# A change to a kernel

A Trainium2 kernel in raw Bass. Each change is traced through the code before it is run; then its result is given, and at the end why.

## The inputs

From the reference program:

~~~python
D_MODEL = 1024
BATCH = 1
SEQ = 512
DEPTH = 1
GRID_W = 64
ATT_HEADS = 8
ATT_KV_HEADS = 2
ATT_HEAD_DIM = 64
ATT_WIDTH = ATT_HEADS * ATT_HEAD_DIM
ATT_KV_WIDTH = ATT_KV_HEADS * ATT_HEAD_DIM
Q_BLOCK = 128
ROPE_THETA = 10000.0
HG_HEADS = 4
HG_DK = 128
HG_DV = 128
HG_WIDTH_K = HG_HEADS * HG_DK
HG_WIDTH_V = HG_HEADS * HG_DV
HG_CHUNK = 64
N_BRANCH = 2
IN_SPLITS = (ATT_WIDTH, ATT_KV_WIDTH, ATT_KV_WIDTH,
             HG_WIDTH_K, HG_WIDTH_K, HG_WIDTH_K, HG_WIDTH_V, HG_WIDTH_V,
             N_BRANCH * D_MODEL)
IN_WIDTH = sum(IN_SPLITS)
PEER_HEADS = 8
PEER_NKEYS = 128
PEER_N_EXPERTS = PEER_NKEYS * PEER_NKEYS
PEER_DKEY = 256
PEER_TOPK = 16
PEER_TOKEN_BLOCK = 128
PLE_DIM = 256
EPS = 1e-6
DEPTH_2 = 2
MIX_A = D_MODEL // 2
RET_HEADS = 4
RET_HEAD_DIM = (D_MODEL - MIX_A) // RET_HEADS
RET_WIDTH = RET_HEADS * RET_HEAD_DIM
IN_COLS = 2 * MIX_A + 4 * RET_WIDTH
CONV_WIDTH = 31
RET_CHUNK = 128
ROPE_BASE = 10000.0
S5_GROUP = 16
S5_STATE = 64
def setup_inputs(seed=0):
    out = dict(first_inputs(seed))
    for name, value in second_inputs(seed + 1).items():
        if name != "x":
            out[name + "_2"] = value
    return out
def setup_inputs(seed=0):
    import zlib
    import numpy as np
    out = dict(_drawn_inputs(seed))
    spreads = {}
    factors = {'norm_mix': 3.305,
     'q_norm': 8.0,
     'k_norm': 8.0,
     'hg_lb_raw': 6.599,
     'hg_out_norm': 11.364,
     'norm_ffn': 20.522,
     'norm_ple': 200.0,
     'conv_b_2': 8.0,
     'cln_g_2': 48.471,
     'cln_b_2': 200.0,
     's5_lam_re_2': 200.0,
     'norm_g_2': 4.999,
     'ada_b_2': 3.746,
     's5_lam_im_2': 64.0,
     's5_log_step_2': 64.0,
     's5_b_re_2': 64.0,
     's5_b_im_2': 64.0,
     's5_c_re_2': 64.0,
     's5_c_im_2': 64.0,
     's5_d_2': 3.492,
     'w_glu_a_2': 3.038,
     'w_glu_b_2': 8.0}
    for name, (base, spread) in spreads.items():
        noise = np.random.default_rng([zlib.crc32(name.encode()), seed]).standard_normal(out[name].shape)
        drawn = base * np.exp(spread * noise) if base else spread * noise
        out[name] = jnp.asarray(drawn.astype(out[name].dtype))
    for name, factor in factors.items():
        out[name] = (out[name] * factor).astype(out[name].dtype)
    return out
~~~

## The kernel

This version passes the check below. Parts that the changes do not touch are left out, as marked.

~~~python
from contextlib import ExitStack
import numpy as np
import concourse.bass as bass
from concourse import mybir
F32 = mybir.dt.float32
U32 = mybir.dt.uint32
ALU = mybir.AluOpType
ACT = mybir.ActivationFunctionType
AX = mybir.AxisListType
P = 128
S = 512
D = 1024
KT = D // P
TT = S // P
EPS = 1e-6
AH, AKV, AD = 8, 2, 64
GH, GD = 4, 128
GC, GB = 64, 16
NCH, NBL = S // GC, GC // GB
PH, PK, PN, PX = 8, 16, 128, 128 * 128
RH = 4
MA = D // 2
CW = 31
FF = 4 * D
SG, SC, SP = 64, 16, 64
ST = 8
SN = S // ST
SB = 4
# ... lines 29 to 45 left out
CONST_AT = {}
# ... lines 47 to 62 left out
    rot = np.zeros((P, P))
# ... lines 64 to 71 left out
    t["cos_ret"], t["sin_ret"] = (np.tile(f(ang), (2, 1)) for f in (np.cos, np.sin))
    rot = np.zeros((P, P))
# ... lines 74 to 103 left out
    return np.ascontiguousarray(out, dtype=np.float32)
# ... lines 105 to 107 left out
class Steps:
    def __init__(self, eng, sem):
        self.eng, self.sem, self.base, self.n = eng, sem, 0, 0
    def mark(self, ins):
        self.n += 1
        ins.then_inc(self.sem, 1)
    def wait(self, lag=0):
        self.eng.wait_ge(self.sem, self.base + (self.n - lag))
    def __call__(self, ins):
        self.mark(ins)
        self.wait()
    def enter(self, i, per):
        self.start, self.per = self.base + self.n, per
        self.base, self.n = i * per + self.start, 0
    def leave(self, count):
        assert self.n == self.per, (self.n, self.per)
        self.base, self.n = self.start + count * self.per, 0
# ... lines 125 to 127 left out
    def const(self, name):
        at, n = CONST_AT[name]
        return self.dram["consts"][:, at:at + n]
    def col(self, name, at=0, n=None):
        a, k = COL_AT[name]
        return self.cols[:, a + at:a + at + (k - at if n is None else n)]
# ... lines 134 to 137 left out
        self.sems, self.core = [], core
# ... lines 139 to 148 left out
    def sb(self, name, shape, dt=F32):
        return self.ctx.enter_context(self.nc.sbuf_tensor(name + self.tag, shape, dt))
    def ps(self, name, shape):
        return self.ctx.enter_context(self.nc.psum_tensor(name + self.tag, shape, F32))
    def sem(self, name):
        self.sems.append(self.nc.alloc_semaphore(name + self.tag))
        return self.sems[-1]
    def block(self):
        return self.ctx.enter_context(self.nc.Block())
def load_stage(core):
    with Stage(core) as st:
        landed = st.sem("landed")
        block = st.block()
# ... lines 162 to 173 left out
        self.core, self.part, R = core, part, self.RING
        self.c = st.sb("c_row", [P, D])
        self.ring = st.sb("ada_ring", [P, R, self.PER, D])
        self.c_landed, self.silu, self.multiplied, self.added = (st.sem(n) for n in ("c_landed", "silu", "ada_multiplied", "added"))
        self.landed = [st.sem(f"ada_landed{s}") for s in range(R)]
        self.loads = 12 * KT // self.PARTS // self.PER
    def gpsimd(self, pool):
        at = self.part * self.loads * P
# ... lines 182 to 195 left out
        mod = self.core.mod
# ... lines 197 to 210 left out
        scale = mod[:, :].rearrange("p (n c k) -> p n c k", c=3, k=KT)[:, :, 1, :]
# ... lines 212 to 216 left out
def linear(core, w, kt, width, chunks, src, evac, token_major=False, engine="scalar", after=None, beside=None):
# ... lines 218 to 220 left out
        ring = st.sb("ring", [P, 2, kt * width])
        acc = st.ps("acc", [P, 2, 4, 512])
        landed = [st.sem("landed0"), st.sem("landed1")]
        some = min(2, kt)
        part_landed = [st.sem(f"part_landed{i}") for i in range(kt // some)]
        multiplied, slot_free = st.sem("multiplied"), st.sem("slot_free")
        side = beside(core, st) if beside else None
        block = st.block()
# ... lines 229 to 276 left out
            def _(dve):
                with dve.Fori(0, chunks // 2) as i:
                    for s in range(2):
                        dve.wait_ge(slot_free, i * 2 + 1 + s)
                        after(dve, i * 2 + s)
# ... lines 282 to 286 left out
            def _(act):
                if side:
                    side.scalar(act)
                take_out(act)
        else:
            @block.vector
            def _(dve):
                take_out(dve)
def tiles_to(dst, per, func=None, scale=1.0):
    def evac(act, c, j, bank):
        out = dst[:, bass.ds(c * per + j, 1), :].rearrange("p a s -> p (a s)")
        return act.activation(out, bank, func or ACT.Copy, scale=scale)
    return evac
def tokens_to(dst, width):
    def evac(act, c, j, bank):
        return act.activation(dst[:, j, bass.ds(c * width, width)], bank, ACT.Copy)
    return evac
def add_to_x(core, per, gate=None, gate_at=0):
    def evac(dve, c, j, bank):
        x = core.xT[:, bass.ds(c * per + j, 1), :].rearrange("p a s -> p (a s)")
        if gate is None:
            return dve.tensor_tensor(x, bank, x, ALU.add)
        return dve.scalar_tensor_tensor(x, bank, gate[:, bass.ds(c * per + j + gate_at, 1)], x,
                                        ALU.mult, ALU.add)
    return evac
def norm(core, gain, bias=None, out=None):
# ... lines 313 to 315 left out
        sq = st.sb("sq", [P, KT, S])
        rstd = st.sb("rstd", [P, S])
        ms = st.ps("ms", [P, S])
        squared, squared2, summed, v_step, rooted, scaled, scaled2 = (st.sem(n) for n in (
            "squared", "squared2", "summed", "v_step", "rooted", "scaled", "scaled2"))
        block = st.block()
# ... lines 322 to 338 left out
        def _(pe):
            for n in range(KT):
                k = n // 2 + HALF * (n % 2)
                pe.wait_ge(squared2 if n % 2 else squared, n // 2 + 1)
                last = pe.matmul(ms[:, :], core.mats["ones"][:, :], sq[:, k, :], start=(n == 0), stop=(n == KT - 1))
            last.then_inc(summed, 1)
# ... lines 345 to 357 left out
        def _(pool):
            pool.wait_ge(v_step, 2)
            for k in range(MINE, KT):
                pool.tensor_tensor(out[:, k, :], core.xT[:, k, :], rstd[:, :], ALU.mult).then_inc(scaled2, 1)
# ... lines 362 to 364 left out
        cs = st.sb("cs", [P, 2, S])
        kr = st.sb("kr", [P, S])
        qr = st.sb("qr", [P, S])
        sq, xn, a1, a2, rstd = (st.sb(n, [P, S]) for n in ("sq", "xn", "a1", "a2", "rstd"))
# ... lines 369 to 371 left out
        sc = st.ps("sc", [P, 4, S])
        pt = st.ps("pt", [P, 2, S])
        po = st.ps("po", [P, 2, S])
        pn, pr = po[:, 0, :], po[:, 1, :]
        landed, squared, summed, v_step, rooted, normed, turned, rotated = (
            st.sem(n) for n in ("landed", "squared", "summed", "v_step", "rooted", "normed", "turned", "rotated"))
        st_unit = st.sem("unit_step")
        scored, maxed, expd, scaled, transposed, copied, mixed, out_done = (
            st.sem(n) for n in ("scored", "maxed", "expd", "scaled", "transposed", "copied", "mixed", "out_done"))
        block = st.block()
        @block.sync
        def _(sp):
            sp.dma_start(cs[:, 0, :], core.const("cos_att")).then_inc(landed, 16)
            sp.dma_start(cs[:, 1, :], core.const("sin_att")).then_inc(landed, 16)
# ... lines 386 to 422 left out
                def mix(a):
                    pe.wait_ge(copied, j * 8 + (4 * a + 4))
                    for b in range(TT):
                        last = pe.matmul(po[64 * a:64 * a + 64, a, :], v[:, b, 64 * a:64 * a + 64],
                                         probT[:, b, a, :], start=(b == 0), stop=(b == TT - 1))
                    last.then_inc(mixed, 1)
# ... lines 429 to 496 left out
        v_step, maxed, expd, sig, kept, gated = (st.sem(x) for x in ("v_step", "maxed", "expd", "sig", "kept", "gated"))
        block = st.block()
# ... lines 499 to 539 left out
        at = st.sb("at", [P, 2, TT, GC])
        state = st.sb("state", [P, 2, P])
        sq, rstd, on = (st.sb(n, [P, S]) for n in ("sq", "rstd", "on"))
# ... lines 543 to 545 left out
        po = st.ps("po", [P, 2, 512])
# ... lines 547 to 551 left out
        block = st.block()
        ident = core.mats["ident"]
        @block.sync
        def _(sp):
            sp.dma_start(reset[:, :, :], core.const("reset").rearrange("p (d s) -> p d s", d=2)).then_inc(landed, 16)
            sp.dma_start(causal[:, :, :, :], core.const("causal").rearrange("p (d t c) -> p d t c", d=2, t=TT)).then_inc(landed, 16)
# ... lines 558 to 691 left out
        v_step = st.sem("v_step")
        block = st.block()
        @block.vector
        def _(dve):
            step = Steps(dve, v_step)
            step(dve.tensor_tensor(y_att[:, :, :], y_att[:, :, :], gates[:, 0:KT, :], ALU.mult))
            step(dve.tensor_tensor(y_hg[:, :, :], y_hg[:, :, :], gates[:, KT:2 * KT, :], ALU.mult))
            dve.tensor_tensor(m[:, :, :], y_att[:, :, :], y_hg[:, :, :], ALU.add)
# ... lines 700 to 735 left out
def peer_scores(core, qT, h_tm, scores):
    with Stage(core) as st:
# ... lines 738 to 740 left out
        landed, transposed, copied, scored, taken = (st.sem(n) for n in ("landed", "transposed", "copied", "scored", "taken"))
        block = st.block()
        @block.sync
        def _(sp):
            sp.dma_start(keys[:, :, :], core.dram["sub_keys"].rearrange("p (h n) -> p h n", n=PN)).then_inc(landed, 16)
# ... lines 746 to 770 left out
        def _(act):
            for n in range(2 * TT):
                act.wait_ge(transposed, n + 1)
                act.activation(h_tm[:, n // 2, (n % 2) * 512:(n % 2 + 1) * 512], pt[:, n % 4, :], ACT.Copy).then_inc(copied, 1)
        @block.vector
        def _(dve):
            for n in range(4 * TT):
                dve.wait_ge(scored, n + 1)
                dve.tensor_copy(scores[:, 2 * n:2 * n + 2, :, :],
                                pq[:, n % 4, :].rearrange("p (h q n) -> p h q n", q=2, n=PN)).then_inc(taken, 1)
            dve.memset(scores[:, UNITS:UNITS + 1, :, :], 0.0)
def peer_experts(core, h_tm, scores, y_tm):
    G = PK // 2
    with Stage(core) as st:
        iota = st.sb("iota", [P, PK])
        sc, rest = st.sb("sc", [P, 2, PN]), st.sb("rest", [P, 2, PN])
# ... lines 787 to 791 left out
        part = st.sb("part", [P, 2, PK], U32)
# ... lines 793 to 802 left out
        po = st.ps("po", [P, D])
# ... lines 804 to 809 left out
        block = st.block()
        @block.sync
        def _(sp):
            sp.dma_start(iota[:, :], core.const("iota16")).then_inc(landed, 16)
# ... lines 814 to 899 left out
        def _(act):
# ... lines 901 to 904 left out
            with act.Fori(0, TT) as t:
                with act.Fori(0, PH // 2) as hh:
                    for par in range(2):
                        unit = t * PH + hh * 2 + par
                        for g in range(2):
# ... lines 910 to 912 left out
                            for s in range(G):
                                act.wait_ge(v_free, unit * PK + (G * g + s + 1))
                                act.activation(diag[:, g, s, :], core.mats["ident"][:, :], ACT.Copy,
                                               scale=wt[:, g, s:s + 1]).then_inc(diag_ready, 1)
# ... lines 917 to 943 left out
        block = st.block()
        @block.tensor
        def _(pe):
            for k in range(KT):
                for t in range(TT):
                    last = pe.transpose(pt[:, k, t * P:(t + 1) * P], y_tm[:, t, k * P:(k + 1) * P], core.mats["ident"][:, :])
                last.then_inc(transposed, 1)
        @block.vector
        def _(dve):
            for k in range(KT):
                dve.wait_ge(transposed, k + 1)
                dve.tensor_tensor(core.xT[:, k, :], pt[:, k, :], core.xT[:, k, :], ALU.add)
# ... lines 956 to 968 left out
def ple(core):
    norm(core, core.col("norm_ple"))
    with Stage(core) as st:
        pT = st.sb("pT", [P, 2, S])
        gate = st.sb("gate", [P, KT, S])
        proj = st.sb("proj", [P, KT, S])
        with Stage(core) as st2:
            landed = st2.sem("landed")
            block = st2.block()
            @block.sync
            def _(sp):
                sp.dma_start(pT[:, :, :], core.dram["pT"].rearrange("p (k s) -> p k s", k=2)).then_inc(landed, 16)
                sp.wait_ge(landed, 16)
        linear(core, core.dram["w_ple_gate"], KT, 512, 2, core.hT, tiles_to(gate, 4, ACT.Sigmoid))
        linear(core, core.dram["w_ple_proj"], 2, 512, 2, pT, tiles_to(proj, 4))
        with Stage(core) as st2:
            v_step = st2.sem("v_step")
            block = st2.block()
            @block.vector
            def _(dve):
                step = Steps(dve, v_step)
                step(dve.tensor_tensor(gate[:, :, :], gate[:, :, :], proj[:, :, :], ALU.mult))
                dve.tensor_tensor(core.xT[:, :, :], core.xT[:, :, :], gate[:, :, :], ALU.add)
def modulated_norm(core, which):
    norm(core, core.gain[:, which * KT:(which + 1) * KT], bias=core.mod[:, 3 * KT * which:3 * KT * which + KT])
def gate_col(which):
    return 3 * KT * which + 2 * KT
def feed_forward(core, layer, beside=None):
# ... lines 997 to 1004 left out
def deep_linear(core, w, src, gate, gate_at, beside=None):
    slices = FF // D
    with Stage(core) as st:
        ring = st.sb("ring", [P, 2, KT * 512])
        acc = st.ps("acc", [P, 4, S])
        landed = [st.sem("landed0"), st.sem("landed1")]
        part_landed = [st.sem(f"part_landed{i}") for i in range(KT // 2)]
        multiplied, added = st.sem("multiplied"), st.sem("added")
        load, scalar, vector = beside(core, st) if beside else (None, None, None)
        block = st.block()
# ... lines 1015 to 1018 left out
        def _(sp):
            for i, sem in enumerate(part_landed):
                part = slice(i * 1024, (i + 1) * 1024)
                sp.dma_start(ring[:, 0, part], w[0:P, part]).then_inc(sem, 16)
            sp.dma_start(ring[:, 1, :], w[P:2 * P, :]).then_inc(landed[1], 16)
            with sp.Fori(1, slices) as i:
                for s in range(2):
                    sp.wait_ge(multiplied, i * 2 - 1 + s)
                    sp.dma_start(ring[:, s, :], w[bass.ds((i * 2 + s) * P, P), :]).then_inc(landed[s], 16)
        @block.tensor
        def _(pe):
# ... lines 1030 to 1037 left out
            for i, sem in enumerate(part_landed):
# ... lines 1039 to 1043 left out
            for half in range(2):
                if half:
                    pe.wait_ge(landed[0], 32)
                    pe.wait_ge(added, 1)
                    multiply(0)
                for n in range(1, slices):
                    pe.wait_ge(landed[n % 2], half * 32 + (n // 2 + n % 2) * 16)
                    multiply(n)
        @block.vector
        def _(dve):
            if beside:
                vector(dve)
            take = add_to_x(core, 4, gate, gate_at)
            with dve.Fori(0, 2) as half:
                dve.wait_ge(multiplied, half * 4 + 4)
# ... lines 1059 to 1210 stand in the diff
        v = st.sb("v", [P, TT, RH * P])
# ... lines 1212 to 1225 stand in the diff
PI_SAFE = 3.1415925
TURN_HI = 6.28125
TURN_MID = float(np.float32(TWO_PI - TURN_HI))
TURN_LO = TWO_PI - TURN_HI - TURN_MID
def reduced(dve, step, x, turns, exact=True):
    step(dve.tensor_scalar(turns, x, 1.0 / TWO_PI, ROUND, ALU.mult, ALU.add))
    step(dve.tensor_scalar(turns, turns, ROUND, None, ALU.subtract))
    for part in (TURN_HI, TURN_MID, TURN_LO) if exact else (TURN_HI, TURN_MID):
        step(dve.scalar_tensor_tensor(x, turns, -part, x, ALU.mult, ALU.add))
def angles(dve, step, sin_of, cos_of):
# ... lines 1236 to 1238 left out
    step(dve.tensor_scalar(cos_of, cos_of, -1.0, np.pi / 2, ALU.mult, ALU.add))
def s5_powers(core, st, p):
    N = 2 * SG
# ... lines 1242 to 1246 left out
    cs = st.sb("cs", [P, 2, N])
# ... lines 1248 to 1250 left out
    landed, v_step, ready, done = (st.sem(n) for n in ("k_landed", "powers_step", "powers_ready", "powers_done"))
    li = core.col("s5_li")
    def load(pool):
        pool.dma_start(sign[:, :], core.const("sign")).then_inc(landed, 16)
        for i, name in enumerate(("power_b", "power_c")):
            pool.dma_start(k[:, i, :, :], core.const(name).rearrange("p (n t) -> p n t", t=ST)).then_inc(landed, 16)
    def scalar(act):
        act.activation(dt[:, :], core.col("s5_step"), ACT.Exp).then_inc(done, 1)
# ... lines 1259 to 1261 left out
        act.activation(cs[:, :, :], cs[:, :, :], ACT.Sin).then_inc(done, 1)
# ... lines 1263 to 1269 left out
        step = Steps(dve, v_step)
# ... lines 1271 to 1324 left out
def s5_to_chunks(core, h2, u):
    with Stage(core) as st:
        p1 = st.ps("p1", [P, 4, 512])
        p2 = st.ps("p2", [P, 4, 512])
        turned, copied, turned2, copied2 = (st.sem(n) for n in ("turned", "copied", "turned2", "copied2"))
        block = st.block()
        ident = core.mats["ident"]
        @block.tensor
        def _(pe):
            for n in range(2 * ST):
                t, half = divmod(n, 2)
                if n >= 4:
                    pe.wait_ge(copied, n - 3)
                for k in range(4):
                    last = pe.transpose(p1[0:SN, n % 4, k * P:(k + 1) * P], core.hT[:, half * 4 + k, t::ST], ident[:, :])
                last.then_inc(turned, 1)
            pe.wait_ge(copied, 2 * ST)
# ... lines 1342 to 1348 left out
        def _(act):
            for n in range(2 * ST):
                t, half = divmod(n, 2)
                act.wait_ge(turned, n + 1)
                act.activation(h2[0:SN, half * 32:(half + 1) * 32, t * SC:(t + 1) * SC],
                               p1[0:SN, n % 4, :].rearrange("p (g c) -> p g c", c=SC), ACT.Copy).then_inc(copied, 1)
            for n in range(SG // 8):
                act.wait_ge(turned2, n + 1)
                act.activation(u[:, n * 8:(n + 1) * 8, :], p2[:, n % 4, :].rearrange("p (g c) -> p g c", c=SN),
                               ACT.Copy).then_inc(copied2, 1)
def s5_scan(core, h2, u, pb, pc, r8, th8):
    GDN = 2 * SB
    ROUNDS = SG // SB
    TAPS = 2 * ST - 1
    N = SB * SN
    with Stage(core) as st:
# ... lines 1365 to 1374 left out
        th, turns, cosT, sinT, decay = (st.sb(n, [P, GDN, SN]) for n in ("th", "turns", "cosT", "sinT", "decay"))
        tp = st.sb("tp", [P, GDN, TAPS, SC])
        x1 = st.sb("x1", [P, 2, SB * (SB + 1) * SC])
        taps = st.sb("taps", [SB * SC, TAPS * SC])
# ... lines 1379 to 1394 left out
        landed = [st.sem(f"landed{par}") for par in range(2)]
        block = st.block()
# ... lines 1397 to 1508 left out
        def _(act):
            def prepare(n, par, first=False):
# ... lines 1511 to 1514 left out
                act.activation(x1[:, :, :].rearrange("p d (g c) -> p d g c", c=(SB + 1) * SC)[:, :, :, 0:SC],
                               bc[:, par, 2, :, :].rearrange("p (d g) c -> p d g c", d=2), ACT.Copy,
                               scale=sign[:, 1:2]).then_inc(x1_made, 1)
# ... lines 1518 to 1532 left out
                act.activation(cosT[:, :, :], turns[:, :, :], ACT.Sin, scale=-1.0, bias=quarter[:, 0:1]).then_inc(sined, 1)
            act.wait_ge(fixed, 80)
            act.wait_ge(v_step, 4)
            prepare_all(act, prepare)
        @block.tensor
        def _(pe):
            ident = core.mats["ident"]
            def turn(n):
                pe.wait_ge(powers, n * 2 + 2)
                for half in range(2):
                    t0 = 0 if half == 0 else ST - 1
                    for q in range(SB):
                        last = pe.transpose(pA[:, half, q * P:(q + 1) * P], tp[:, half * SB + q, t0:t0 + ST, :], ident[:, :])
                    last.then_inc(w1_turned, 1)
# ... lines 1547 to 1597 left out
def s5_from_chunks(core, z, zT):
    with Stage(core) as st:
        zt = st.sb("zt", [SN, ST, D])
        pt = st.ps("pt", [P, 4, 512])
        turned, copied, activated = (st.sem(n) for n in ("turned", "copied", "activated"))
        block = st.block()
        @block.scalar
        def _(act):
            for t in range(ST):
                act.activation(zt[0:SN, t, :].rearrange("p (g c) -> p g c", c=SC), z[0:SN, :, t * SC:(t + 1) * SC],
                               ACT.Gelu_apprx_tanh).then_inc(activated, 1)
        @block.tensor
        def _(pe):
            pe.wait_ge(activated, ST)
            for k in range(KT):
                if k >= 4:
                    pe.wait_ge(copied, k - 3)
# ... lines 1615 to 1617 left out
                last.then_inc(turned, 1)
        @block.vector
        def _(dve):
            for k in range(KT):
                dve.wait_ge(turned, k + 1)
                dve.tensor_copy(zT[:, k, :].rearrange("p (c t) -> p t c", t=ST),
                                pt[:, k % 4, :].rearrange("p (t c) -> p t c", c=SN)).then_inc(copied, 1)
def second_mixer1(core, p):
# ... lines 1626 to 1633 left out
    with Stage(core) as st:
        gate = st.sb("gate", [P, KT, S])
# ... lines 1636 to 1638 left out
        with Stage(core) as st2:
            v_step = st2.sem("v_step")
            block = st2.block()
            @block.vector
            def _(dve):
                step = Steps(dve, v_step)
                step(dve.tensor_tensor(gate[:, :, :], gate[:, :, :], lin[:, :, :], ALU.mult))
                at = gate_col(2)
                for k in range(KT):
                    dve.scalar_tensor_tensor(core.xT[:, k, :], gate[:, k, :], core.mod[:, at + k:at + k + 1],
                                             core.xT[:, k, :], ALU.mult, ALU.add)
def feed_forward_and_s5(core):
    with Stage(core) as st:
        p = Powers(st)
        feed_forward(core, 0, lambda core, st: s5_powers(core, st, p))
        second_mixer1(core, p)
def final_norm(core):
    norm(core, core.col("norm_f"), out=core.xT)
def lay_out_more(f, d):
    d["w_peer"] = by_chunks(f["peer_wq"][0], 512)
    d["sub_keys"] = f["peer_subkeys"][0].reshape(2 * PH, PN, P).transpose(2, 0, 1).reshape(P, -1)
    d["peer_u"], d["peer_v"] = f["peer_u"][0], f["peer_v"][0]
    d["pT"] = by_chunks(f["p"][0, 0].T, S)
    d["w_ple_gate"] = by_chunks(f["ple_gate"][0], 512)
    d["w_ple_proj"] = by_chunks(f["ple_proj"][0], 512)
# ... lines 1664 to 1674 stand in the diff
        w = f["w_fc2_2"][i].reshape(FF // D, D, 2, 512)
        d[f"w_fc2_{i}"] = np.concatenate([by_chunks(w[k, :, n], 512) for n in range(2) for k in range(FF // D)])
    d["w_glu_a"], d["w_glu_b"] = (by_chunks(f[n][0], 512) for n in ("w_glu_a_2", "w_glu_b_2"))
    d["s5_d"] = f["s5_d_2"]
    b = [f[n][0].transpose(2, 0, 1, 3) for n in ("s5_b_re_2", "s5_b_im_2")]
    c = [f[n][0].transpose(3, 0, 1, 2) for n in ("s5_c_re_2", "s5_c_im_2")]
    four = np.stack([np.concatenate(p, 0) for p in (b, b[::-1], c, c[::-1])], 1)
    d["s5_bc"] = (four.reshape(P, 4, 2, SG // SB, SB, SC).transpose(3, 0, 1, 2, 4, 5).reshape(SG // SB * P, -1))
def build(nc, dram, out):
    core = Core(nc, dram)
    with ExitStack() as ctx:
        def sb(name, shape):
            return ctx.enter_context(nc.sbuf_tensor(name, shape, F32))
        core.xT = sb("xT", [P, KT, S])
        core.hT = sb("hT", [P, KT, S])
        core.cols = sb("cols", [P, N_COLS])
        core.mats = {n: sb(n, [P, P]) for n in ("ident", "ones", "ones64", "rot_att")}
        core.mod, core.gain = sb("mod", [P, 12 * KT]), sb("gain", [P, 4 * KT])
# ... lines 1693 to 1695 left out
        with Stage(core) as st:
# ... lines 1697 to 1699 left out
            def _(sp):
                sp.dma_start(out.rearrange("p (k s) -> p k s", k=KT), core.xT[:, :, :]).then_inc(written, 16)
                sp.wait_ge(written, 16)
def by_chunks(w, width):
    k, n = w.shape
    return np.ascontiguousarray(
        w.reshape(k // P, P, n // width, width).transpose(2, 1, 0, 3).reshape(-1, k // P * width))
def columns(v):
    return v.reshape(-1, P).T
def lay_out(a):
# ... lines 1710 to 1713 left out
    part = [w_in[:, o[i]:o[i + 1]] for i in range(9)]
    pair = np.arange(AH).reshape(2, 4).T.reshape(-1)
# ... lines 1716 to 1753 left out
~~~

## The check

Each version is built for the chip and then run in the instruction-level simulator with its race detector on. The run must end, and the outputs must be finite and agree with the reference within bounds. A version can fail by a data race, a semaphore race, a deadlock, NaN or inf, wrong values, a read of memory that it has not written, or a refusal by the build. The simulator fills memory that was never written with NaN and refuses most reads of bytes that still belong to an earlier tile. The race detector takes semaphore waits and drains, with what follows from them, as order. Queue order serves between TensorE's matmuls and transposes, except in the row-tile case below; on another engine it does not order a compute instruction's write after an earlier compute instruction's read, whatever the distance. It also counts as data races, when nothing orders them, two engines on one PSUM bank and 32-partition quadrant, reads included; two matmuls from different row tiles of one tiling mode into one bank and quadrant; and two Pool instructions in which different Q7 cores both read or both write the same 16 partitions, the cores being counted from each operand's start partition. A wait on an engine's compute instruction covers its earlier compute instructions. Most reads of SBUF or PSUM bytes last written under another tensor's name are refused, padding included.

## Change 1, to the kernel above

~~~diff
--- before.py
+++ after.py
@@ -1059,152 +1059,13 @@
                 for j in range(4):
                     last = take(dve, half, j, acc[:, j, :])
                 last.then_inc(added, 1)
-def conv_and_retention(core, apad, gate, qk, v, conv, o):
-    pad = CW // 2
-    with Stage(core) as st:
-        cs = st.sb("cs", [P, 2, S])
-        rot = st.sb("rot", [P, P])
-        turned_ = st.sb("turned_", [P, 8, S])
-        decay = st.sb("decay", [P, RH, TT, S])
-        w = st.sb("w", [P, 4, S])
-        pr = st.ps("pr", [P, 2, S])
-        sc = st.ps("sc", [P, 2, S])
-        po = st.ps("po", [P, 2, S])
-        landed, v_step, turned, copied, p_step, scored, taken, weighted, mixed, out_done = (st.sem(n) for n in (
-            "landed", "v_step", "turned", "copied", "p_step", "scored", "taken", "weighted", "mixed", "out_done"))
-        block = st.block()
-        @block.sync
-        def _(sp):
-            for dst, name in ((rot[:, :], "rot_ret"), (cs[:, 0, :], "cos_ret"), (cs[:, 1, :], "sin_ret")):
-                sp.dma_start(dst, core.const(name)).then_inc(landed, 16)
-            sp.dma_start(decay[:, :, :, :], core.const("decay").rearrange("p (h t s) -> p h t s", h=RH, t=TT)).then_inc(landed, 16)
-        @block.vector
-        def _(dve):
-            step = Steps(dve, v_step)
-            a = apad[:, :, pad:pad + S]
-            step.mark(dve.memset(apad[:, :, 0:pad], 0.0))
-            step.mark(dve.memset(apad[:, :, pad + S:], 0.0))
-            step(dve.tensor_tensor(a, a, gate[:, :, :], ALU.mult))
-            taps = core.col("conv_w").rearrange("p (j w) -> p j w", w=CW)
-            for j in range(4):
-                step.mark(dve.tensor_scalar(conv[:, j, :], apad[:, j, 0:S], taps[:, j, 0:1],
-                                            core.col("conv_b", j, 1), ALU.mult, ALU.add))
-            with dve.Fori(1, CW) as tap:
-                step.enter(tap - 1, 4)
-                for j in range(4):
-                    step.wait(lag=3)
-                    step.mark(dve.scalar_tensor_tensor(
-                        conv[:, j, :], apad[:, j, bass.ds(tap, S)], taps[:, j, bass.ds(tap, 1)], conv[:, j, :],
-                        ALU.mult, ALU.add))
-                step.leave(CW - 1)
-        @block.tensor
-        def _(pe):
-            pe.wait_ge(landed, 64)
-            for i in range(8):
-                if i >= 2:
-                    pe.wait_ge(copied, i - 1)
-                pe.matmul(pr[:, i % 2, :], rot[:, :], qk[:, i, :], start=True, stop=True).then_inc(turned, 1)
-            pe.wait_ge(p_step, 3)
-            for u in range(RH * TT + 2):
-                if u < RH * TT:
-                    h, m = divmod(u, TT)
-                    if u >= 2:
-                        pe.wait_ge(taken, u - 1)
-                    pe.matmul(sc[:, u % 2, :], qk[:, 4 + h, m * P:(m + 1) * P], qk[:, h, :],
-                              start=True, stop=True).then_inc(scored, 1)
-                if u >= 2:
-                    h, m = divmod(u - 2, TT)
-                    pe.wait_ge(weighted, u - 1)
-                    if m == 0 and h >= 2:
-                        pe.wait_ge(out_done, h - 1)
-                    pe.matmul(po[:, h % 2, :], v[:, m, h * P:(h + 1) * P], w[:, m, :], start=(m == 0),
-                              stop=(m == TT - 1)).then_inc(mixed, 1)
-        @block.scalar
-        def _(act):
-            for i in range(8):
-                act.wait_ge(turned, i + 1)
-                act.activation(turned_[:, i, :], pr[:, i % 2, :], ACT.Copy).then_inc(copied, 1)
-            for u in range(RH * TT + 4):
-                if u < RH * TT:
-                    act.wait_ge(scored, u + 1)
-                    if u >= 4:
-                        act.wait_ge(mixed, u - 3)
-                    act.activation(w[:, u % 4, :], sc[:, u % 2, :], ACT.Copy, scale=P ** -0.5).then_inc(taken, 1)
-                if u >= 7 and u % TT == 3:
-                    h = u // TT - 1
-                    act.wait_ge(mixed, TT * (h + 1))
-                    act.activation(o[:, h, :], po[:, h % 2, :], ACT.Copy).then_inc(out_done, 1)
-        @block.gpsimd
-        def _(pool):
-            step = Steps(pool, p_step)
-            pool.wait_ge(landed, 64)
-            pool.wait_ge(copied, 8)
-            step.mark(pool.tensor_tensor(qk[:, :, :], qk[:, :, :], cs[:, 0, :].unsqueeze(1).to_broadcast([P, 8, S]), ALU.mult))
-            step(pool.tensor_tensor(turned_[:, :, :], turned_[:, :, :], cs[:, 1, :].unsqueeze(1).to_broadcast([P, 8, S]), ALU.mult))
-            step(pool.tensor_tensor(qk[:, :, :], qk[:, :, :], turned_[:, :, :], ALU.add))
-            for u in range(RH * TT):
-                h, m = divmod(u, TT)
-                pool.wait_ge(taken, u + 1)
-                pool.tensor_tensor(w[:, m, :], w[:, m, :], decay[:, h, m, :], ALU.mult).then_inc(weighted, 1)
-def conv_and_retention_norms(core, conv, o, gate, cat):
-    with Stage(core) as st:
-        sq = st.sb("sq", [P, 8, S])
-        mu = st.sb("mu", [P, S])
-        rstd = st.sb("rstd", [P, S])
-        rh = st.sb("rh", [P, RH, S])
-        pm = st.ps("pm", [P, 2, S])
-        ph = st.ps("ph", [P, RH, S])
-        v_step, squared, summed, rooted = (st.sem(n) for n in ("v_step", "squared", "summed", "rooted"))
-        block = st.block()
-        ones = core.mats["ones"]
-        @block.tensor
-        def _(pe):
-            for j in range(4):
-                last = pe.matmul(pm[:, 0, :], ones[:, :], conv[:, j, :], start=(j == 0), stop=(j == 3))
-            last.then_inc(summed, 1)
-            pe.wait_ge(squared, 1)
-            for h in range(RH):
-                last = pe.matmul(ph[:, h, :], ones[:, :], sq[:, 4 + h, :], start=True, stop=True)
-            last.then_inc(summed, 1)
-            pe.wait_ge(squared, 2)
-            for j in range(4):
-                last = pe.matmul(pm[:, 1, :], ones[:, :], sq[:, j, :], start=(j == 0), stop=(j == 3))
-            last.then_inc(summed, 1)
-        @block.scalar
-        def _(act):
-            act.activation(sq[:, 4:8, :], o[:, :, :], ACT.Square).then_inc(squared, 1)
-            act.wait_ge(v_step, 2)
-            act.activation(sq[:, 0:4, :], conv[:, :, :], ACT.Square).then_inc(squared, 1)
-            act.wait_ge(v_step, 3)
-            act.activation(rh[:, :, :], rh[:, :, :], ACT.Sqrt).then_inc(rooted, 1)
-            act.wait_ge(v_step, 4)
-            act.activation(rstd[:, :], rstd[:, :], ACT.Sqrt).then_inc(rooted, 1)
-            act.wait_ge(v_step, 5 + 1 + 2 + 4)
-            for j in range(4):
-                act.activation(cat[:, j, :], conv[:, j, :], ACT.Silu, bias=core.col("cln_b", j, 1))
-        @block.vector
-        def _(dve):
-            step = Steps(dve, v_step)
-            dve.wait_ge(summed, 1)
-            step(dve.tensor_scalar(mu[:, :], pm[:, 0, :], 1.0 / MA, None, ALU.mult))
-            step(dve.tensor_tensor(conv[:, :, :], conv[:, :, :], mu[:, :].unsqueeze(1).to_broadcast([P, 4, S]), ALU.subtract))
-            dve.wait_ge(summed, 2)
-            step(dve.tensor_scalar(rh[:, :, :], ph[:, :, :], 1.0 / P, EPS, ALU.mult, ALU.add))
-            dve.wait_ge(summed, 3)
-            step(dve.tensor_scalar(rstd[:, :], pm[:, 1, :], 1.0 / MA, EPS, ALU.mult, ALU.add))
-            dve.wait_ge(rooted, 1)
-            step(dve.reciprocal(rh[:, :, :], rh[:, :, :]))
-            step(dve.tensor_tensor(o[:, :, :], o[:, :, :], rh[:, :, :], ALU.mult))
-            step(dve.tensor_tensor(cat[:, 4:8, :], o[:, :, :], gate[:, :, :], ALU.mult))
-            dve.wait_ge(rooted, 2)
-            step(dve.reciprocal(rstd[:, :], rstd[:, :]))
-            for j in range(4):
-                step.mark(dve.scalar_tensor_tensor(conv[:, j, :], conv[:, j, :], core.col("cln_g", j, 1), rstd[:, :],
-                                                   ALU.mult, ALU.mult))
+CONV_STEPS = 2 + 2 * (2 + 2 * CW)
 def second_mixer0(core):
     modulated_norm(core, 0)
+    pad = CW // 2
     d = core.dram
     with Stage(core) as st:
+        ring = st.sb("ring", [P, 2, KT * 512])
         apad = st.sb("apad", [P, 4, S + CW - 1])
         agate = st.sb("agate", [P, 4, S])
         qk = st.sb("qk", [P, 8, S])
@@ -1212,14 +1073,283 @@
         g = st.sb("g", [P, 4, S])
         conv = st.sb("conv", [P, 4, S])
         o = st.sb("o", [P, RH, S])
-        linear(core, d["w2_val"], KT, 256, 2, core.hT, tiles_to(apad[:, :, CW // 2:CW // 2 + S], 2))
-        linear(core, d["w2_gate"], KT, 256, 2, core.hT, tiles_to(agate, 2, ACT.Sigmoid))
-        linear(core, d["w2_qk"], KT, 512, 2, core.hT, tiles_to(qk, 4))
-        linear(core, d["w2_v"], KT, 256, 2, core.hT, tokens_to(v, 256), token_major=True)
-        linear(core, d["w2_g"], KT, 256, 2, core.hT, tiles_to(g, 2, ACT.Silu))
-        conv_and_retention(core, apad, agate, qk, v, conv, o)
-        conv_and_retention_norms(core, conv, o, g, core.hT)
-    linear(core, d["w2_out"], KT, 512, 2, core.hT, add_to_x(core, 4, core.mod, gate_col(0)), engine="vector")
+        cs = st.sb("cs", [P, 2, S])
+        rot = st.sb("rot", [P, P])
+        decay = st.sb("decay", [P, RH, TT, S])
+        w = st.sb("w", [P, 4, S])
+        r1, r2 = st.sb("r1", [P, 2, S]), st.sb("r2", [P, 2, S])
+        sq = st.sb("sq", [P, 4, S])
+        mu, rstd, rh = (st.sb(n, [P, S]) for n in ("mu", "rstd", "rh"))
+        acc = st.ps("acc", [P, 3, S])
+        pr = st.ps("pr", [P, 2, S])
+        po = st.ps("po", [P, 2, S])
+        pstat = st.ps("pstat", [P, S])
+        part_landed = [st.sem(f"part_landed{i}") for i in range(4)]
+        w_landed = [st.sem(f"w_landed{s}") for s in range(2)]
+        (tables, made, taken, added, v_step, turned, turn_free, roped, weighted, mixed, summed, stat_free, centred,
+         squared, rooted, a_done, r_done) = (st.sem(n) for n in (
+             "tables", "made", "taken", "added", "v_step", "turned", "turn_free", "roped", "weighted", "mixed", "summed",
+             "stat_free", "centred", "squared", "rooted", "a_done", "r_done"))
+        block = st.block()
+        ones = core.mats["ones"]
+        chunks = [d["w2_va"][i * P:(i + 1) * P, :] for i in range(2)]
+        chunks += [d["w2_qk"][i * P:(i + 1) * P, :] for i in range(2)]
+        chunks += [d["w2_v"][:, :], d["w2_g"][:, :]]
+        chunks += [d["w2_out"][i * P:(i + 1) * P, :] for i in range(2)]
+        @block.sync
+        def _(sp):
+            for i, sem in enumerate(part_landed):
+                part = slice(i * 1024, (i + 1) * 1024)
+                sp.dma_start(ring[:, 0, part], chunks[0][:, part]).then_inc(sem, 16)
+            sp.dma_start(ring[:, 1, :], chunks[1]).then_inc(w_landed[1], 16)
+            for dst, name in ((rot[:, :], "rot_ret"), (cs[:, 0, :], "cos_ret"), (cs[:, 1, :], "sin_ret")):
+                sp.dma_start(dst, core.const(name)).then_inc(tables, 16)
+            for c in range(2, 8):
+                sp.wait_ge(made, 4 * (c - 1))
+                sp.dma_start(ring[:, c % 2, :], chunks[c]).then_inc(w_landed[c % 2], 16)
+                if c == 3:
+                    sp.dma_start(decay[:, :, :, :], core.const("decay").rearrange("p (h t s) -> p h t s", h=RH, t=TT)).then_inc(tables, 16)
+        @block.tensor
+        def _(pe):
+            def at(c, k, j):
+                return ring[:, c % 2, k * 512 + j * P:k * 512 + (j + 1) * P]
+            def bank_free(n):
+                if n >= 27:
+                    pe.wait_ge(added, n - 26)
+                elif n >= 3:
+                    pe.wait_ge(taken, n - 2)
+            def job(n):
+                c, j = divmod(n, 4)
+                if j == 0:
+                    pe.wait_ge(w_landed[c % 2], 16 * (c // 2 + c % 2))
+                bank_free(n)
+                for k in range(KT):
+                    if c == 4:
+                        last = pe.matmul(acc[:, n % 3, :], core.hT[:, k, j * P:(j + 1) * P],
+                                         ring[:, 0, k * 512:(k + 1) * 512], start=(k == 0), stop=(k == KT - 1))
+                    else:
+                        last = pe.matmul(acc[:, n % 3, :], at(c, k, j), core.hT[:, k, :], start=(k == 0), stop=(k == KT - 1))
+                last.then_inc(made, 1)
+            def turn(i):
+                if i >= 2:
+                    pe.wait_ge(turn_free, i - 1)
+                pe.wait_ge(taken, 9 + i)
+                pe.matmul(pr[:, i % 2, :], rot[:, :], qk[:, i, :], start=True, stop=True).then_inc(turned, 1)
+            def score(u):
+                h, m = divmod(u, TT)
+                if u < 2:
+                    pe.wait_ge(turn_free, 7 + u)
+                else:
+                    pe.wait_ge(weighted, u - 1)
+                if m == 0:
+                    pe.wait_ge(roped, 2 * h + 2)
+                pe.matmul(pr[:, u % 2, :], qk[:, 2 * h + 1, m * P:(m + 1) * P], qk[:, 2 * h, :],
+                          start=True, stop=True).then_inc(turned, 1)
+            def mix(u):
+                h, m = divmod(u, TT)
+                pe.wait_ge(weighted, u + 1)
+                if m == 0 and h >= 2:
+                    pe.wait_ge(r_done, h - 1)
+                pe.matmul(po[:, h % 2, :], v[:, m, h * P:(h + 1) * P], w[:, u % 4, :], start=(m == 0),
+                          stop=(m == TT - 1)).then_inc(mixed, 1)
+            def mean():
+                pe.wait_ge(v_step, CONV_STEPS)
+                for j in range(4):
+                    last = pe.matmul(pstat[:, :], ones[:, :], conv[:, j, :], start=(j == 0), stop=(j == 3))
+                last.then_inc(summed, 1)
+            def variance():
+                pe.wait_ge(squared, 4)
+                for j in range(4):
+                    last = pe.matmul(pstat[:, :], ones[:, :], sq[:, j, :], start=(j == 0), stop=(j == 3))
+                last.then_inc(summed, 1)
+            def head(h):
+                pe.wait_ge(squared, 5 + h)
+                pe.wait_ge(stat_free, 2 + h)
+                pe.matmul(pstat[:, :], ones[:, :], sq[:, h, :], start=True, stop=True).then_inc(summed, 1)
+            def out(n, k):
+                src = conv[:, k, :] if k < 4 else o[:, k - 4, :]
+                return pe.matmul(acc[:, n % 3, :], at(n // 4, k, n % 4), src, start=(k == 0), stop=(k == KT - 1))
+            for part, sem in enumerate(part_landed):
+                pe.wait_ge(sem, 16)
+                for j in range(3):
+                    for k in (2 * part, 2 * part + 1):
+                        last = pe.matmul(acc[:, j, :], at(0, k, j), core.hT[:, k, :], start=(k == 0), stop=(k == KT - 1))
+                    if part == 3:
+                        last.then_inc(made, 1)
+            bank_free(3)
+            for k in range(KT):
+                last = pe.matmul(acc[:, 0, :], at(0, k, 3), core.hT[:, k, :], start=(k == 0), stop=(k == KT - 1))
+            last.then_inc(made, 1)
+            for n in range(4, 17):
+                job(n)
+            mean()
+            pe.wait_ge(tables, 64)
+            turn(0)
+            turn(1)
+            job(17)
+            turn(2)
+            turn(3)
+            job(18)
+            variance()
+            turn(4)
+            turn(5)
+            job(19)
+            turn(6)
+            turn(7)
+            job(20)
+            score(0)
+            score(1)
+            job(21)
+            pe.wait_ge(taken, 20)
+            mix(0)
+            score(2)
+            mix(1)
+            score(3)
+            job(22)
+            mix(2)
+            score(4)
+            mix(3)
+            score(5)
+            job(23)
+            for u in range(4, RH * TT):
+                mix(u)
+                if u + 2 < RH * TT:
+                    score(u + 2)
+                if u % TT == 1:
+                    head(u // TT - 1)
+            pe.wait_ge(w_landed[0], 64)
+            pe.wait_ge(a_done, 4)
+            for n in range(24, 27):
+                bank_free(n)
+                for k in range(4):
+                    out(n, k)
+                if n == 25:
+                    head(3)
+            for k in range(4, KT):
+                pe.wait_ge(r_done, k - 3)
+                for n in range(24, 27):
+                    last = out(n, k)
+                    if k == KT - 1:
+                        last.then_inc(made, 1)
+            for n in range(27, 32):
+                if n == 28:
+                    pe.wait_ge(w_landed[1], 64)
+                bank_free(n)
+                for k in range(KT):
+                    last = out(n, k)
+                last.then_inc(made, 1)
+        @block.scalar
+        def _(act):
+            def take(n, dst, func=ACT.Copy):
+                act.wait_ge(made, n + 1)
+                act.activation(dst, acc[:, n % 3, :], func).then_inc(taken, 1)
+            for j in range(4):
+                take(2 * j, apad[:, j, pad:pad + S])
+                take(2 * j + 1, agate[:, j, :], ACT.Sigmoid)
+            for i in range(8):
+                take(8 + i, qk[:, i, :])
+            take(16, v[:, 0, :])
+            act.wait_ge(centred, 1)
+            for j in range(4):
+                act.activation(sq[:, j, :], conv[:, j, :], ACT.Square).then_inc(squared, 1)
+            take(17, v[:, 1, :])
+            take(18, v[:, 2, :])
+            act.wait_ge(stat_free, 2)
+            act.activation(rstd[:, :], rstd[:, :], ACT.Sqrt).then_inc(rooted, 1)
+            take(19, v[:, 3, :])
+            take(20, g[:, 0, :], ACT.Silu)
+            for j in range(4):
+                act.wait_ge(centred, 2 + j)
+                act.activation(conv[:, j, :], conv[:, j, :], ACT.Silu, bias=core.col("cln_b", j, 1)).then_inc(a_done, 1)
+            for j in range(1, 4):
+                take(20 + j, g[:, j, :], ACT.Silu)
+            for h in range(RH):
+                act.wait_ge(mixed, TT * (h + 1))
+                act.activation(sq[:, h, :], po[:, h % 2, :], ACT.Square).then_inc(squared, 1)
+                act.wait_ge(stat_free, 3 + h)
+                act.activation(rh[:, :], rh[:, :], ACT.Sqrt).then_inc(rooted, 1)
+        @block.vector
+        def _(dve):
+            step = Steps(dve, v_step)
+            taps = core.col("conv_w").rearrange("p (j w) -> p j w", w=CW)
+            def convolve(pair):
+                for j in pair:
+                    dve.wait_ge(taken, 2 * j + 2)
+                    a = apad[:, j, pad:pad + S]
+                    step.mark(dve.tensor_tensor(a, a, agate[:, j, :], ALU.mult))
+                step.wait()
+                for j in pair:
+                    step.mark(dve.tensor_scalar(conv[:, j, :], apad[:, j, 0:S], taps[:, j, 0:1],
+                                                core.col("conv_b", j, 1), ALU.mult, ALU.add))
+                for tap in range(1, CW):
+                    for j in pair:
+                        step.wait(lag=1)
+                        step.mark(dve.scalar_tensor_tensor(conv[:, j, :], apad[:, j, tap:tap + S], taps[:, j, tap:tap + 1],
+                                                           conv[:, j, :], ALU.mult, ALU.add))
+            def rope(i):
+                dve.wait_ge(turned, i + 1)
+                if i >= 2:
+                    dve.wait_ge(roped, i - 1)
+                step.mark(dve.tensor_tensor(r1[:, i % 2, :], qk[:, i, :], cs[:, 0, :], ALU.mult))
+                dve.tensor_tensor(r2[:, i % 2, :], pr[:, i % 2, :], cs[:, 1, :], ALU.mult).then_inc(turn_free, 1)
+                step.wait()
+                dve.wait_ge(turn_free, i + 1)
+                dve.tensor_tensor(qk[:, i, :], r1[:, i % 2, :], r2[:, i % 2, :], ALU.add).then_inc(roped, 1)
+            def weigh(u):
+                h, m = divmod(u, TT)
+                dve.wait_ge(turned, 9 + u)
+                if u >= 4:
+                    dve.wait_ge(mixed, u - 3)
+                dve.scalar_tensor_tensor(w[:, u % 4, :], pr[:, u % 2, :], P ** -0.5, decay[:, h, m, :],
+                                         ALU.mult, ALU.mult).then_inc(weighted, 1)
+            def head_sum(h):
+                dve.wait_ge(summed, 3 + h)
+                dve.tensor_scalar(rh[:, :], pstat[:, :], 1.0 / P, EPS, ALU.mult, ALU.add).then_inc(stat_free, 1)
+            def head_out(h):
+                dve.wait_ge(rooted, 2 + h)
+                dve.wait_ge(taken, 21 + h)
+                step(dve.reciprocal(rh[:, :], rh[:, :]))
+                step(dve.tensor_tensor(rh[:, :], rh[:, :], g[:, h, :], ALU.mult))
+                dve.tensor_tensor(o[:, h, :], po[:, h % 2, :], rh[:, :], ALU.mult).then_inc(r_done, 1)
+            step.mark(dve.memset(apad[:, :, 0:pad], 0.0))
+            step(dve.memset(apad[:, :, pad + S:], 0.0))
+            convolve((0, 1))
+            convolve((2, 3))
+            assert step.n == CONV_STEPS, step.n
+            dve.wait_ge(summed, 1)
+            dve.tensor_scalar(mu[:, :], pstat[:, :], 1.0 / MA, None, ALU.mult).then_inc(stat_free, 1)
+            dve.wait_ge(stat_free, 1)
+            dve.tensor_tensor(conv[:, :, :], conv[:, :, :], mu[:, :].unsqueeze(1).to_broadcast([P, 4, S]),
+                              ALU.subtract).then_inc(centred, 1)
+            dve.wait_ge(tables, 64)
+            for i in range(4):
+                rope(i)
+            dve.wait_ge(summed, 2)
+            dve.tensor_scalar(rstd[:, :], pstat[:, :], 1.0 / MA, EPS, ALU.mult, ALU.add).then_inc(stat_free, 1)
+            rope(4)
+            rope(5)
+            dve.wait_ge(rooted, 1)
+            step(dve.reciprocal(rstd[:, :], rstd[:, :]))
+            rope(6)
+            rope(7)
+            for j in range(4):
+                dve.scalar_tensor_tensor(conv[:, j, :], conv[:, j, :], core.col("cln_g", j, 1), rstd[:, :],
+                                         ALU.mult, ALU.mult).then_inc(centred, 1)
+            for u in range(RH * TT):
+                weigh(u)
+                if u >= 7 and u % TT == 3:
+                    head_sum(u // TT - 1)
+                if u >= 8 and u % TT == 0:
+                    head_out(u // TT - 2)
+            head_out(2)
+            head_sum(3)
+            head_out(3)
+            for n in range(24, 32):
+                dve.wait_ge(made, n + 1)
+                x = core.xT[:, n - 24, :]
+                at = gate_col(0) + n - 24
+                dve.scalar_tensor_tensor(x, acc[:, n % 3, :], core.mod[:, at:at + 1], x,
+                                         ALU.mult, ALU.add).then_inc(added, 1)
 def feed_forward1(core):
     feed_forward(core, 1)
 TWO_PI = 2.0 * np.pi
@@ -1664,11 +1794,14 @@
     d["ada_w"] = f["ada_w_2"].transpose(0, 2, 1).reshape(-1, 2, P, D).transpose(0, 2, 1, 3).reshape(-1, 2 * D)
     d["c_row"] = f["c_2"].reshape(1, D)
     w = f["w_in_2"][0]
-    for i, name in enumerate(("w2_val", "w2_gate")):
-        d[name] = by_chunks(w[:, i * MA:(i + 1) * MA], 256)
-    d["w2_qk"] = by_chunks(w[:, 2 * MA:4 * MA], 512)
-    d["w2_v"] = by_chunks(w[:, 4 * MA:5 * MA], 256)
-    d["w2_g"] = by_chunks(w[:, 5 * MA:], 256)
+    val, gate = w[:, 0:MA], w[:, MA:2 * MA]
+    pairs = [x[:, j * P:(j + 1) * P] for j in range(4) for x in (val, gate)]
+    d["w2_va"] = by_chunks(np.concatenate(pairs, 1), 512)
+    q, k = w[:, 2 * MA:3 * MA], w[:, 3 * MA:4 * MA]
+    pairs = [x[:, h * P:(h + 1) * P] for h in range(RH) for x in (q, k)]
+    d["w2_qk"] = by_chunks(np.concatenate(pairs, 1), 512)
+    d["w2_v"] = by_chunks(w[:, 4 * MA:5 * MA], 512)
+    d["w2_g"] = by_chunks(w[:, 5 * MA:], 512)
     d["w2_out"] = by_chunks(f["w_out_2"][0], 512)
     for i in range(2):
         d[f"w_fc1_{i}"] = by_chunks(f["w_fc1_2"][i], 512)
~~~

### Trace

1. Hunks in order.
 - Hunk 1 removes `conv_and_retention` and `conv_and_retention_norms`, adds `CONV_STEPS`, and gives `second_mixer0` its own `ring` [P, 2, 4096].
 - Hunk 2 replaces five `linear` calls, the two helpers and the output `linear` by one block. PSUM: `acc` 3 banks, `pr` 2, `po` 2, `pstat` 1. Semaphores: `part_landed` ×4, `w_landed` ×2 and 17 more. There are eight weight chunks, and jobs n = 0..31 use bank n % 3. Every engine but Pool gets a new body.
 - Hunk 3 lays out `w2_va` (val/gate interleaved), `w2_qk` (q/k interleaved), and `w2_v`, `w2_g` at width 512.

2. Space. PSUM is 3 + 2 + 2 + 1 = 8 banks, exactly full. The new SBUF tiles come to about 163 KiB: ring 32, apad 8.5, qk 16, decay 32, cs 4, rot 0.5, r1 and r2 8, mu/rstd/rh 6, and seven 8 KiB tiles. xT and hT add 32, mats 2, and mod with gain 0.5. That is near 198 KiB plus `cols`, whose width is in lines left out. The Trainium skill's SBUF page gives about 208 KiB usable, so no overflow shows.

3. Layout. Chunk 0 holds val0, gate0, val1, gate1, and `take(2 * j, apad…)`, `take(2 * j + 1, agate…)` match. `w2_qk` puts q of head h at tile 2h and k at 2h+1, and `score` reads `qk[:, 2 * h + 1, …]` as stationary and `qk[:, 2 * h, :]` as moving. `job` with c == 4 gives token-major v. The order of columns agrees throughout.

4. Could an `acc` bank be rewritten before it is read? `bank_free(n)` waits `taken` ≥ n-2, so take n-3 is done. Scalar takes run 0..15, 16, 17, 18, 19, 20, 21, 22, 23, in strict index order. For n ≥ 27 the wait is `added` ≥ n-26, covering output n-3. The ring side: chunk 2 waits `made` ≥ 4, so slot 0 is free; chunk 6 waits 20, chunk 7 waits 24. Sound.

5. Convolution. Steps are 2 memsets, then per pair 2 products, 2 first taps and 30·2 further taps: 64. The total 2 + 128 = 130 equals `CONV_STEPS` = 2 + 2·(2 + 62). `step.wait(lag=1)` before tap 1 of the pair's first tile requires that tile's first write to be done. `convolve` waits `taken` ≥ 2j+2, so val j and gate j are both in. `mean` waits 130, and the mean subtraction follows `summed` ≥ 1, so PE has finished reading `conv`.

6. Rope and scores. `turn(i)` waits `taken` ≥ 9+i (take 8+i) and, from i = 2, `turn_free` ≥ i-1. Rope rewrites `r1[i % 2]` after `roped` ≥ i-1. `score(0)` needs `turn_free` ≥ 7 (rope 6 has read pr[0]); `score(5)` needs `weighted` ≥ 4 (weigh 3). `weigh(15)` waits `turned` ≥ 24 and `mixed` ≥ 12. Every slot reuse is covered.

7. Can the middle deadlock? Job 17 needs taken 15. Take 16 is followed by `centred` ≥ 1, which needs `mean`, issued before job 17. Job 19 needs take 16. The variance needs `squared` 4, available after `centred` 1. `rooted` 1 needs `stat_free` 2, given after rope 3; turns 0 to 3 precede `variance`. `score(0)` needs rope 6, after `rooted` 1. `mix(8)` needs `r_done` 1: head_out(0) follows weigh(8), whose score(8) PE issues at u = 6. No cycle through u = 15.

8. Statistics bank. `variance` writes `pstat` after `squared` 4, which implies the mean was read. `head(h)` waits `stat_free` ≥ 2+h, and `squared` ≥ 5+h. The Square reads `po[h % 2]` on Scalar; Vector reads the same bank only after `rooted` ≥ 2+h. The next writer, `mix` of head h+2, waits `r_done` ≥ h+1. Bank sharing is ordered.

9. Reuse of `rh`. head_sum(1) waits `summed` 4, from head(1) at u = 9, after mix(8) waited `r_done` 1; so head_out(0) has finished reading `rh`. Likewise head_sum(2) through mix(12) and `r_done` 2. For head_sum(3), `summed` 6 comes from head(3), which waits `squared` 8 and `stat_free` 5. Nothing before it waits `r_done` 3, while head_out(2)'s last instruction reads `rh`. On Vector, queue order does not order that write after the read. A possible write-after-read race, provided head_sum(3) is reached at all.

10. Weight semaphores, counted one by one. Slot 1: `sp.dma_start(ring[:, 1, :], chunks[1]).then_inc(w_landed[1], 16)` gives 16, then c = 3, 5, 7 give 32, 48, 64. Slot 0: chunk 0 arrives in four parts, each `.then_inc(sem, 16)` on `part_landed[i]`, and none on `w_landed[0]`. Then c = 2, 4, 6 in `.then_inc(w_landed[c % 2], 16)` give 16, 32, 48. The loop is `range(2, 8)`, so 48 is the final value.

11. The waits on them. In `job` the count is `16 * (c // 2 + c % 2)`: c = 1 → 16, c = 2 → 16, c = 3 → 32, c = 4 → 32, c = 5 → 48. All agree. By the same formula c = 6 is 48 and c = 7 is 64. The tail has `pe.wait_ge(w_landed[1], 64)` at n == 28, which agrees. Before n = 24 it has `pe.wait_ge(w_landed[0], 64)`, against a maximum of 48.

12. Could another increment supply the last 16? The semaphore is made in this stage by `w_landed = [st.sem(f"w_landed{s}") …]`; constants go to `tables`, and no other printed line names it. PE therefore stops there for ever. head(3) and outputs 24 to 31 lie behind it. Vector stops in head_sum(3) at `summed` ≥ 6 (only 5 arrive), and Scalar stops at `stat_free` ≥ 6.

13. Anything met earlier? `tables` reaches 48 plus 16 for `decay`, and both engines wait 64. The Silu on `conv` follows `centred` 2+j, and PE has finished with `conv` by then. Each tile is written before it is read: `sq` by Square, `rh` by head_sum, `o` by head_out. Vector operands take at most one PSUM tensor each. No fault precedes the tail.

14. Weighing. The stall on `w_landed[0]` is independent of schedule. The `rh` race of step 9 needs head_sum(3) to issue, which the same stall prevents, so it ranks second. The forecast is a hang of PE in `second_mixer0`.

Verdict before the run: it deadlocks (chance of passing: 2 in 100).

### Result

The version deadlocked.

~~~text
DeadlockException: Deadlock detected!
simulate(): machine quiescent with 7 timeline(s) still parked — deadlock:
  The program has branches, so an instruction said to be still to come may never run.
  Core 0: PE is stuck at I-5140 (EventSemaphore, just before kernel.py:1171): w_landed0_34 (Sem126) is 48 and must be >= 64. Everything found on this core that adds to it has run; SP I-4798 (DMACopy, kernel.py:1109) is the last in program order.
  Core 0: PL is stuck at I-5737 (EventSemaphore, just before kernel.py:361): barrier_Pool_Activation_PE_DVE_SP_gather (Sem96) is 1 and must be >= 4. SP I-5815 (Drain, just before kernel.py:233) would add 1, but comes 1 instruction after I-5735, where SP is stuck; 66 more instructions would add to it.
  Core 0: SP is stuck at I-5735 (EventSemaphore, just after kernel.py:1109): barrier_Pool_Activation_PE_DVE_SP_release (Sem97) is 0 and must be >= 1. PL I-5738 (EventSemaphore, just before kernel.py:361) would add 4, but comes 1 instruction after I-5737, where PL is stuck; 16 more instructions would add to it.
  Core 0: DVE is stuck at I-5700 (TensorScalarPtr, kernel.py:1307): summed_34 (Sem138) is 5 and must be >= 6. PE I-5152 (Matmult, kernel.py:1168) would add 1, but comes 10 instructions after I-5140, where PE is stuck.
  Core 0: ACT is stuck at I-5300 (Activation, kernel.py:1270): stat_free_34 (Sem139) is 5 and must be >= 6. DVE I-5700 (TensorScalarPtr, kernel.py:1307) would add 1, but DVE is stuck at it.
~~~

## Trying a fix

Steps 10 to 12 found it: PE at I-5140 awaits `w_landed0_34` ≥ 64, and it stands at 48; DVE and ACT starve behind it. The tail must ask for 48. Step 9's `rh` overwrite then becomes reachable, so `head_sum` must also await `r_done`.

~~~diff
--- before.py
+++ after.py
@@ -1218,5 +1218,5 @@
                 if u % TT == 1:
                     head(u // TT - 1)
-            pe.wait_ge(w_landed[0], 64)
+            pe.wait_ge(w_landed[0], 48)
             pe.wait_ge(a_done, 4)
             for n in range(24, 27):
@@ -1305,4 +1305,6 @@
             def head_sum(h):
                 dve.wait_ge(summed, 3 + h)
+                if h:
+                    dve.wait_ge(r_done, h)
                 dve.tensor_scalar(rh[:, :], pstat[:, :], 1.0 / P, EPS, ALU.mult, ALU.add).then_inc(stat_free, 1)
             def head_out(h):
~~~

Chunk 6 is the third load counted on `w_landed[0]`, so 48 is reached exactly when its weights are in slot 0. `head_out(h - 1)` always stands before `head_sum(h)` on Vector, so the wait for `r_done` ≥ h can be met and orders the write of `rh` after its last read. The remaining risk is a race or value error in the tail, which has never run; a recount of its banks and semaphores shows none. Chance of passing: 89 in 100.

The patched version passed the check.

The run confirms that the tail ends with 48 and that outputs agree with the reference; the patched version was not run on a chip. The first hunk cures the stall. The second, which no run tested alone, orders `rh` and gives up issuing head_sum(3) before head_out(2) ends. For h = 1 and 2 it adds no order, since `mix` already waited for `r_done`. A separate `rh` tile per head would serve instead, if SBUF has room for it, which the printed lines do not settle.

## Why change 1 failed

A wait above the sum of all increments never ends: the code and the message give this rule. The Trainium skill's page on debugging hangs lists unsatisfiable semaphore waits as a cause, so a chip would hang too (not run). Before the change the output went through its own `linear` call, with that call's own semaphores.

The second fault, found by reading, rests on the check's rule that Vector's queue order does not order a write after an earlier read. The old `rh` was [P, RH, S], with a slice for each head, so no head's values were written over another's.

The trace in hindsight. Steps 10 to 12 decided the stall.

Step 9's second fault is sound on the printed code: `mix` waits for at most `r_done` 2, so nothing orders head_sum(3)'s write after head_out(2)'s read. That it would be reported once the stall is gone was not run. The patched version does not have it, since head_sum(3) there waits for `r_done` 3. Whether that race would harm a chip is not settled by the result.

Step 2 rested in part on the left-out width of `cols`; the program built and ran, which settles space.

To carry over. For each semaphore, add up the increments that can arrive before a wait can be passed, and compare every wait's count with that sum, the last wait included. Work moved onto another semaphore, as the first weight chunk is here, no longer counts.
